# A change to a kernel

A Trainium2 kernel in raw Bass. Each change is traced through the code before it is run; then its result is given, and at the end why.

## The inputs

From the reference program:

~~~python
D_MODEL = 1024
BATCH = 1
SEQ = 256
DEPTH = 2
CTX_LEN = 256
GRID_W = 64
CHUNK = 128
BRANCH_W = 512
N_BRANCH = 3
N_HEADS_RWKV = 8
HEAD_DIM_RWKV = BRANCH_W // N_HEADS_RWKV
DECAY_LORA = 64
AAA_LORA = 64
MV_LORA = 32
GATE_LORA = 128
N_HEADS_RET = 4
HEAD_DIM_RET = BRANCH_W // N_HEADS_RET
N_HEADS_HGRN = 4
HEAD_DIM_HGRN = BRANCH_W // N_HEADS_HGRN
D_FF = 4 * D_MODEL
ROPE_BASE = 10000.0
NORM_EPS = 1e-6
RWKV_LN_EPS = 64e-5
L2_EPS = 1e-12
RWKV_SIZES = (BRANCH_W, BRANCH_W, BRANCH_W, DECAY_LORA, DECAY_LORA, AAA_LORA, AAA_LORA, GATE_LORA)
N_RWKV_IN = 3 * BRANCH_W + 2 * DECAY_LORA + 2 * AAA_LORA + GATE_LORA
N_RET_IN = 4 * BRANCH_W
N_HGRN_IN = 5 * BRANCH_W
N_GATE_IN = N_BRANCH * D_MODEL
N_IN = N_RWKV_IN + N_RET_IN + N_HGRN_IN + N_GATE_IN
kernel_name = 'hybrid_rwkv7_retnet_hgrn2_prefix_dit'
~~~

The reference program's inputs, by name, type and shape:

~~~text
x: float32 [1, 256, 1024]
c: float32 [1, 1024]
ctx: float32 [1, 256, 1024]
c_ctx: float32 [1024]
ada_w: float32 [2, 1024, 6144]
ada_b: float32 [2, 6144]
norm1_w: float32 [2, 1024]
norm2_w: float32 [2, 1024]
w_in: float32 [2, 1024, 9600]
rwkv_mu: float32 [2, 1920]
rwkv_w0: float32 [2, 2, 512]
rwkv_w_up: float32 [2, 2, 64, 512]
rwkv_a0: float32 [2, 2, 512]
rwkv_a_up: float32 [2, 2, 64, 512]
rwkv_g_up: float32 [2, 128, 512]
rwkv_k_k: float32 [2, 512]
rwkv_k_a: float32 [2, 512]
rwkv_r_k: float32 [2, 512]
rwkv_lnx_w: float32 [2, 512]
rwkv_lnx_b: float32 [2, 512]
rwkv_v0: float32 [1, 512]
rwkv_v_down: float32 [1, 1024, 32]
rwkv_v_up: float32 [1, 32, 512]
ret_decay: float32 [2, 2, 4]
hgrn_lb: float32 [2, 2, 512]
hgrn_norm_w: float32 [2, 512]
w_branch: float32 [2, 3, 512, 1024]
w_out: float32 [2, 1024, 1024]
mlp_w1: float32 [2, 1024, 4096]
mlp_w2: float32 [2, 4096, 1024]
final_norm_w: float32 [1024]
~~~

## The kernel

This version passes the check below. Parts that the changes do not touch are left out, as marked.

~~~python
import numpy as np
import concourse.bass as bass
import concourse.mybir as mybir
from contextlib import ExitStack
F32 = mybir.dt.float32
F32R = mybir.dt.float32r
U32 = mybir.dt.uint32
ALU = mybir.AluOpType
ACT = mybir.ActivationFunctionType
P = 128
D = 1024
KT = D // P
N = 512
NC = 256
L = 2
BW = 512
NT = BW // P
C = 64
M = N // C
FF = 4 * D
GRID = 64
# ... lines 22 to 28 stand in the diff
K_STRICT, K_INCL, K_LEV = 512, 640, 768
K_HLEV = 1152
# ... lines 31 to 51 left out
RT_A = 11264
RT_CS, RT_LAG, RT_STRIP = 10240, 14336, 16640
RT_QK, RT_V, RT_O, RT_ROT = 19712, 21760, 23808, 25344
RW_D = [4096, 11776]
RW_SCR, RW_KK, RW_SQ, RW_KS, RW_VT = 19456, 21504, 22016, 22528, 23040
RW_RKV, RW_SMALL, RW_W, RW_VD = 23552, 25088, 26624, 28928
(KR, BT, KTI, LT, TT, ABT, MT, AKT, RR, YK, BTT, KTT, WW) = (
    0, 1024, 1536, 2048, 2560, 3072, 3584, 4096, 4608, 5120, 6144, 6656, 7168)
HG_F, HG_Q, HG_K, HG_A, HG_V, HG_T = 6144, 10240, 14336, 18432, 24576, 26624
# ... lines 61 to 75 stand in the diff
    out += [("ret", l, c, j) for c in range(NT) for j in range(3)]
    out += [("small", l, j) for j in range(3 if l == 0 else 4)]
    out += [("rw", l, c, j) for c in range(NT) for j in (1, 0, 2)]
    out += [("hf", l, h, j) for h in range(4) for j in range(4)]
    return out + [("hi", l, q) for q in range(4)]
def split_order(l):
    out = mixer_order(l)
    for f in range(KT):
        out += [("ga", l, f, b) for b in range(3)] + [("br", l, f, 0), ("br", l, f, 2)]
# ... lines 85 to 88 left out
def schedule_slots():
    out = []
    def ada(*place):
        for what in ADA_AT.get(place, ()):
            if what is not None:
                out.extend(("ada", *what, q) for q in range(4))
    for l in range(L):
        ada("start", l)
        for key in split_order(l):
            out.append(key)
            if key[0] == "ret" and key[3] == 1:
                ada("rk", l, key[2])
# ... lines 101 to 108 stand in the diff
        self.sem, self.name, self.log, self.known, self.n = ctx.enter_context(nc.semaphore(name)), name, log, known, 0
    def step(self, key=None, by=1):
        self.n += by
        if key is not None:
            self.also(key)
        return by
    def also(self, key):
        assert key not in self.log, key
        self.log[key] = (self.name, self.n)
    def at(self, *key):
        if self.known is None:
            return 1
        name, n = self.known[key]
        assert name == self.name, (key, name, self.name)
        return n
# ... lines 124 to 126 left out
        self.loaded, self.held, self.where, self.before = loaded, held, {}, []
# ... lines 128 to 130 left out
        self.before = sorted({self.held[i] for i in range(b, b + self.width) if i in self.held}, key=str)
# ... lines 132 to 136 left out
        drained = [self.known[("drained", *key)] for key in self.before]
# ... lines 138 to 141 left out
def build_program(nc, known, wts, wsm, vec, con, rcon, xin, xscr, vscr, out):
    log = {}
    with ExitStack() as ctx:
        place = {}
        def sb(name, shape, dt=F32):
            t = ctx.enter_context(nc.sbuf_tensor(name, shape, dt))
            place[name] = nc.sbuf_base - 4 * int(np.prod(shape[1:]))
            return t
        ring = sb("weight_ring", [P, RING, SLOT])
        high = sb("weights_high", [P, HIGHS, SLOT], F32R)
        hT = sb("normed", [P, KT, N])
        normed_hi = sb("normed_high", [P, KT, N], F32R)
        vfirst = sb("v_first", [P, NT, N])
# ... lines 155 to 162 stand in the diff
        ring_r = same_place("weight_ring", "weight_ring_parts", [P, RING, SLOT])
# ... lines 164 to 178 left out
        mid_filled, out_filled = counter("mid_filled"), counter("out_filled")
        vec_cond, act_cond = counter("vec_cond"), counter("act_cond")
        vec_norm, act_norm = counter("vec_norm"), counter("act_norm")
        vec_ret, act_ret, pool_ret = counter("vec_ret"), counter("act_ret"), counter("pool_ret")
        vec_rwkv, act_rwkv, pool_rwkv = counter("vec_rwkv"), counter("act_rwkv"), counter("pool_rwkv")
# ... lines 184 to 186 left out
        weights = [counter(f"weights_{i}") for i in range(RING)]
        loaded_vectors, loaded_x = counter("loaded_vectors"), counter("loaded_x")
        loaded_constants = counter("loaded_constants")
        loaded_ret_constants, loaded_small_weights = counter("loaded_ret_constants"), counter("loaded_small_weights")
# ... lines 191 to 206 left out
        split_at = {key: i for i, key in enumerate(splits)}
        def wk(off, n=N):
            return work[:, off:off + n]
# ... lines 210 to 226 left out
        def by_blocks(at, other, b, n, within=1):
# ... lines 228 to 231 left out
            return [(0, 0, NC), (1, NC, N)] if l < L - 1 else [(1, NC, N)]
        def rspan(l):
            s = live(l)
            return s[0][1], s[-1][2]
        def first_query(l):
            lo = rspan(l)[0]
            return lo, N - lo, lo // C
        def ada_steps(rows, what):
# ... lines 240 to 243 left out
        ret_order = [("P", 0), ("R", 0), ("P", 1), ("A", 0), ("R", 1), ("O", 0), ("P", 2), ("A", 1), ("N", 0), ("R", 2),
                     ("O", 1), ("P", 3), ("A", 2), ("N", 1), ("R", 3), ("O", 2), ("A", 3), ("N", 2), ("O", 3), ("N", 3)]
# ... lines 246 to 255 left out
        def _(eng):
            mm = nc.tensor.matmul
            def slot(*key):
                i = slot_at[key]
                eng.wait_ge(weights[i % RING].sem, 16 * (i // RING + 1))
                return ring[:, i % RING, :]
# ... lines 262 to 323 left out
            def norm(l, which):
# ... lines 325 to 331 left out
                mm(ps[:, 0:t1 - t0], ones, work[:, TN + 2560:TN + 2560 + t1 - t0], start=True, stop=True).then_inc(
                    out_filled.sem, out_filled.step(("squares summed", l, which)))
            rows = []
            def modulation(*place):
                for what in ADA_AT.get(place, ()):
                    finished = ada_steps(rows, what)
                    if what is not None:
# ... lines 339 to 350 stand in the diff
                        ps = outb.fill("ada columns", *before)
                        for free in outb.freed():
                            eng.wait_ge(*free)
                        for j in range(4):
                            last = mm(ps[:, 2 * j:2 * j + 2], wk(ROWS2 + P * j, P), kcol(K_SEL, 2), start=True, stop=True)
                        last.then_inc(out_filled.sem, out_filled.step(("ada columns", *before)))
            eng.wait_ge(loaded_vectors.sem, loaded_vectors.at("vectors"))
            eng.wait_ge(act_cond.sem, act_cond.at("cond silu"))
            for l in range(L):
# ... lines 360 to 365 left out
                for what, c in ret_order:
                    qk = RT_QK + 1024 * (c % 2)
                    A = RT_A + 1536 * (c % 2)
# ... lines 369 to 394 left out
                        eng.wait_ge(vec_ret.sem, vec_ret.at("drained", "rA", l, c, 2))
                        eng.wait_ge(act_ret.sem, act_ret.at("drained", "rv tile", l, 3))
# ... lines 397 to 431 left out
                        eng.wait_ge(act_rwkv.sem, act_rwkv.at("drained", "small", l, 3))
# ... lines 433 to 480 left out
                        eng.wait_ge(act_rwkv.sem, act_rwkv.at("drained", "vT", l, c))
# ... lines 482 to 490 left out
                                eng.wait_ge(vec_rwkv.sem, vec_rwkv.at("drained", "l1", l, c, d))
                            else:
                                eng.wait_ge(vec_rwkv.sem, vec_rwkv.at("drained", "dT", l, c, d, j - 1))
# ... lines 494 to 499 left out
                            eng.wait_ge(act_rwkv.sem, act_rwkv.at("drained", "Z", l, c, d, j))
                            if j > 1:
                                eng.wait_ge(vec_rwkv.sem, vec_rwkv.at("drained", "dR", l, c, d, j - 1))
# ... lines 503 to 515 left out
                        eng.wait_ge(vec_rwkv.sem, vec_rwkv.at("drained", "dR", l, c, d, 5))
# ... lines 517 to 522 left out
                        eng.wait_ge(act_rwkv.sem, act_rwkv.at("drained", "uk", l, c, d))
# ... lines 524 to 541 left out
                                    eng.wait_ge(vec_rwkv.sem, vec_rwkv.at("S", l, c, d, i))
                                if i == 1:
                                    eng.wait_ge(vec_rwkv.sem, vec_rwkv.at("drained", "pt", l, c, d))
# ... lines 545 to 559 left out
                                eng.wait_ge(vec_rwkv.sem, vec_rwkv.at("S", l, c, d, i))
# ... lines 561 to 564 left out
                                eng.wait_ge(vec_rwkv.sem, vec_rwkv.at("drained", "rr", l, c, d))
# ... lines 566 to 577 left out
                                last.then_inc(out_filled.sem, out_filled.step(("O", l, c, d)))
# ... lines 579 to 625 left out
                def hout(h):
                    eng.wait_ge(act_hgrn.sem, act_hgrn.at("drained", "hl", l, h, 7))
                    eng.wait_ge(act_hgrn.sem, act_hgrn.at("drained", "hl", l, h, 8))
                    if h == 0:
                        eng.wait_ge(act_hgrn.sem, act_hgrn.at("drained", "hi tile", l, 3))
# ... lines 631 to 633 left out
                    A = HG_A + 1536 * h
# ... lines 635 to 653 left out
                for h in range(4):
# ... lines 655 to 658 left out
                    mm(ps[:, 0:w], ones, wk(HG_T + 512 + 512 * (h % 2))[:, lo:N], start=True, stop=True).then_inc(
                        mid_filled.sem, mid_filled.step(("hN", l, h)))
                t0, t1 = rspan(l)
                eng.wait_ge(act_hgrn.sem, act_hgrn.at("drained", "hf", l, 3, 3))
                for f in range(KT):
                    for b in range(3):
                        gate = split("ga", l, f, b)
                        ps = dense.fill("ga", l, f, b)
                        for free in dense.freed():
                            eng.wait_ge(*free)
# ... lines 669 to 676 stand in the diff
                        ps = dense.fill("br", l, f, b)
# ... lines 678 to 719 left out
        def _(eng):
            tt, ts, stt, cp = (nc.vector.tensor_tensor, nc.vector.tensor_scalar, nc.vector.scalar_tensor_tensor,
# ... lines 722 to 731 left out
                        vec_hgrn.sem, vec_hgrn.step(("drained", "hd", l, h) if half else None))
# ... lines 733 to 786 left out
            def weights_low(upto):
                while split_low[0] < upto:
                    n = split_low[0]
                    split_low[0] += 1
                    i = slot_at[splits[n]]
                    o = slice(0, slot_size(splits[n]))
                    eng.wait_ge(weights[i % RING].sem, 16 * (i // RING + 1))
                    eng.wait_ge(act_split.sem, act_split.at("weights high", n))
                    tt(ring_r[:, i % RING, o], ring[:, i % RING, o], high[:, n % HIGHS, o].bitcast(F32), ALU.subtract).then_inc(
# ... lines 796 to 802 stand in the diff
            t = [dcol(D_TMP + 8 * i, 8) for i in range(4)]
# ... lines 804 to 810 left out
            tt(t[3], t[1], t[2], ALU.add).then_inc(vec_cond.sem, vec_cond.step())
# ... lines 812 to 827 left out
            def modulation(*place):
                for what in ADA_AT.get(place, ()):
                    for l_, a in ada_steps(rows, what):
                        eng.wait_ge(out_filled.sem, out_filled.at("ada columns", l_, a))
                        ps = outb.get("ada columns", l_, a)[:, 0:8].rearrange("p (j s) -> p j s", s=2)
                        bias = pcol(l_, "adab", 4 * a, 4).rearrange("p (j s) -> p j s", s=1).broadcast_to([P, 4, 2])
                        tt(mods[l_][:, 4 * a:4 * a + 4, :], ps, bias, ALU.add).then_inc(vec_cond.sem, vec_cond.step(("drained", "ada columns", l_, a)))
                        eng.wait_ge(vec_cond.sem, vec_cond.n)
# ... lines 836 to 840 left out
            eng.wait_ge(loaded_constants.sem, loaded_constants.at("constants"))
            for l in range(L):
# ... lines 843 to 845 left out
                ts(dcol(D_HMU, 15), pcol(l, "mu", 0, 15), 0.5, None, ALU.mult).then_inc(vec_cond.sem, vec_cond.step())
                eng.wait_ge(vec_cond.sem, vec_cond.n)
                ts(dcol(D_QMU, 15), pcol(l, "mu", 0, 15), 0.25, None, ALU.mult).then_inc(vec_cond.sem, vec_cond.step())
                eng.wait_ge(vec_cond.sem, vec_cond.n)
                ts(dcol(D_OMU, 15), pcol(l, "mu", 0, 15), -1.0, 1.0, ALU.mult, ALU.add).then_inc(vec_cond.sem, vec_cond.step())
                eng.wait_ge(vec_cond.sem, vec_cond.n)
                ts(dcol(D_OMKA, 4), pcol(l, "ka", 0, 4), -1.0, 1.0, ALU.mult, ALU.add).then_inc(vec_cond.sem, vec_cond.step())
                eng.wait_ge(vec_cond.sem, vec_cond.n)
                eng.wait_ge(act_cond.sem, act_cond.at("ret decay exp", l))
                ts(dcol(D_LG, 8), dcol(D_LG, 8), -1.0, None, ALU.mult).then_inc(vec_cond.sem, vec_cond.step(("vectors derived", l)))
# ... lines 856 to 858 left out
                        add_squares(l, 1, k)
# ... lines 860 to 876 stand in the diff
                    if what == "P":
# ... lines 878 to 883 stand in the diff
                            rot, x_ = wk(RT_ROT + 1024 * (c % 2) + 512 * i)[:, t0:N], wk(qk + 512 * i)[:, t0:N]
                            tt(rot, rot, wk(RT_CS + 512)[:, t0:N], ALU.mult).then_inc(vec_ret.sem, vec_ret.step())
                            eng.wait_ge(vec_ret.sem, vec_ret.n)
                            tt(x_, x_, wk(RT_CS)[:, t0:N], ALU.mult).then_inc(vec_ret.sem, vec_ret.step())
                            eng.wait_ge(vec_ret.sem, vec_ret.n)
# ... lines 889 to 894 stand in the diff
                            if lo == 0:
                                eng.wait_ge(mid_filled.sem, mid_filled.at("rA", l, c, i))
                                ps = mid.get("rA", l, c, i)
                                tt(wk(A + 512 * i, 256), ps[:, 0:256], wk(S + 128 - 128 * i, 256), ALU.mult).then_inc(vec_ret.sem, vec_ret.step())
                                eng.wait_ge(vec_ret.sem, vec_ret.n)
# ... lines 900 to 903 left out
                            tt(wk(A + 512 * i + 256, 256), ps, wk(S + 384 + 128 - 128 * i, 256),
                                        ALU.mult).then_inc(vec_ret.sem, vec_ret.step())
                            if lo == 0:
                                vec_ret.also(("drained", "rA", l, c, i))
                            elif i == 1:
                                vec_ret.also(("drained", "rA", l, c, 0))
# ... lines 910 to 914 left out
                                        wk(S + 128 - 128 * i, 256), ALU.mult).then_inc(vec_ret.sem, vec_ret.step(("drained", "rA", l, c, 2) if i else None))
# ... lines 916 to 924 left out
                        eng.wait_ge(act_ret.sem, act_ret.at("drained", "rg", l, c))
# ... lines 926 to 928 left out
                def mix(i, dst, key):
# ... lines 930 to 934 left out
                    tt(sides.rearrange("p (r t) -> p r t", t=GRID), grid[:, 1:5, 0:64], grid[:, 1:5, 2:66], ALU.add).then_inc(
# ... lines 936 to 938 left out
                    stt(dst[:, NC:N], sides, dcol(D_QMU + i), dst[:, NC:N], ALU.mult, ALU.add).then_inc(vec_rwkv.sem, vec_rwkv.step())
                    eng.wait_ge(vec_rwkv.sem, vec_rwkv.n)
                    eng.wait_ge(pool_rwkv.sem, pool_rwkv.at("neighbours", l, i))
                    if ctx:
                        stt(dst[:, 0:NC], wk(raw + 654, NC), dcol(D_HMU + i), dst[:, 0:NC], ALU.mult, ALU.add).then_inc(vec_rwkv.sem, vec_rwkv.step())
                        eng.wait_ge(vec_rwkv.sem, vec_rwkv.n)
                    stt(dst[:, NC:N], wk(raw + 654 + NC, NC), dcol(D_QMU + i), dst[:, NC:N], ALU.mult, ALU.add).then_inc(vec_rwkv.sem, vec_rwkv.step(key))
                    eng.wait_ge(vec_rwkv.sem, vec_rwkv.n)
                eng.wait_ge(x_saved.sem, x_saved.at("x saved", l))
                weights_low(split_at["small", l, 2] + 1)
                for j in range(3):
                    mix(12 + j, wk(RW_SMALL + 512 * j), ("mixed", l, 12 + j))
                    weights_low(split_at["small", l, j] + HIGHS + 1)
                if l > 0:
                    weights_low(split_at["small", l, 3] + HIGHS + 1)
                for c in range(NT):
                    r, k = wk(RW_RKV), wk(RW_RKV + 512)
                    vv = vfirst[:, c, :] if l == 0 else wk(RW_RKV + 1024)
                    def decay_sums(d):
# ... lines 958 to 961 left out
                        nc.vector.tensor_tensor_scan(G, msk, sg, 0.0, ALU.mult, ALU.add).then_inc(vec_rwkv.sem, vec_rwkv.step(("decay sums", l, c, d)))
                        eng.wait_ge(vec_rwkv.sem, vec_rwkv.n)
                    mix(4 + c, k, ("mixed", l, 4 + c))
                    ts(wk(RW_KK), k, pcol(l, "kk", c), None, ALU.mult).then_inc(vec_rwkv.sem, vec_rwkv.step(("kk raw", l, c)))
# ... lines 966 to 1000 left out
                    def values():
# ... lines 1002 to 1028 left out
                        tt(chunks(B + ABT, m0=m0), ps[:, m0:, 64:128], over_chunks(kcol(K_INCL + 64 * d, 64), 64, m0), ALU.mult).then_inc(vec_rwkv.sem, vec_rwkv.step(("drained", "gb", l, c, d)))
# ... lines 1030 to 1038 left out
                        tt(chunks(B + AKT, m0=m0), ps[:, m0:, 64:128], over_chunks(kcol(K_INCL + 64 * d, 64), 64, m0), ALU.mult).then_inc(vec_rwkv.sem, vec_rwkv.step(("drained", "gk", l, c, d)))
# ... lines 1040 to 1048 left out
                                    ALU.subtract).then_inc(vec_rwkv.sem, vec_rwkv.step(("drained", "l1", l, c, d)))
# ... lines 1050 to 1057 left out
                                tt(wk(B + o), wk(B + o), mid.get(n, l, c, d, j), ALU.subtract).then_inc(vec_rwkv.sem, vec_rwkv.step(("drained", n, l, c, d, j)))
                                eng.wait_ge(vec_rwkv.sem, vec_rwkv.n)
                        if j == 2:
                            stt(ks, ks, pcol(l, "rk", c), r[:, lo:N], ALU.mult, ALU.mult).then_inc(vec_rwkv.sem, vec_rwkv.step(("bonus terms", l, c)))
# ... lines 1062 to 1073 left out
                                    ALU.add).then_inc(vec_rwkv.sem, vec_rwkv.step(("drained", "pt", l, c, d)))
# ... lines 1075 to 1082 left out
                                        work[:, B + WW + e:B + WW + e + 1], None, ALU.mult).then_inc(vec_rwkv.sem, vec_rwkv.step(("S", l, c, d, i + 1)))
                            eng.wait_ge(vec_rwkv.sem, vec_rwkv.n)
                            vec_rwkv.also(("drained", "dS", l, c, d, i))
                    eng.wait_ge(out_filled.sem, out_filled.at("O", l, c, 0))
                    cp(wk(RW_SCR)[:, lo:N], outb.get("O", l, c, 0)[:, lo:N]).then_inc(vec_rwkv.sem, vec_rwkv.step(("drained", "O", l, c, 0)))
                    eng.wait_ge(vec_rwkv.sem, vec_rwkv.n)
                    eng.wait_ge(out_filled.sem, out_filled.at("O", l, c, 1))
                    tt(wk(RW_SCR)[:, lo:N], wk(RW_SCR)[:, lo:N], outb.get("O", l, c, 1)[:, lo:N], ALU.add).then_inc(vec_rwkv.sem, vec_rwkv.step(("drained", "O", l, c, 1)))
# ... lines 1091 to 1105 left out
                    eng.wait_ge(big_filled.sem, big_filled.at("gate", l, c))
                    tt(wk(Y[0] + 512 * c)[:, lo:N], wk(RW_SCR)[:, lo:N], big.get("gate", l, c)[:, 0:w], ALU.mult).then_inc(vec_rwkv.sem, vec_rwkv.step(("drained", "gate", l, c)))
# ... lines 1108 to 1156 left out
                hgrn_tail(l, 3)
# ... lines 1158 to 1164 stand in the diff
                    tt(merged_lo[:, f, t0:t1], wk(MG + 512 * f)[:, t0:t1], merged_hi[:, f, t0:t1].bitcast(F32), ALU.subtract).then_inc(
                        vec_merge.sem, vec_merge.step(("merged split", l, f)))
                    eng.wait_ge(vec_merge.sem, vec_merge.n)
                for f in range(KT):
                    mg = wk(MG + 512 * f)[:, t0:t1]
                    weights_low(split_at["ga", l, f, 2] + HIGHS)
                    for b in range(3):
                        eng.wait_ge(dense_filled.sem, dense_filled.at("br", l, f, b))
                        eng.wait_ge(act_merge.sem, act_merge.at("drained", "ga", l, f, b))
# ... lines 1174 to 1177 left out
                        if b:
                            tt(mg, mg, o, ALU.add).then_inc(vec_merge.sem, vec_merge.step(("merged", l, f) if b == 2 else None))
# ... lines 1180 to 1204 left out
                            vec_mlp.sem, vec_mlp.step(("drained", "m1", l, f)))
# ... lines 1206 to 1219 left out
        def _(eng):
# ... lines 1221 to 1224 left out
            eng.dma_start(kc[:, :], con).then_inc(loaded_constants.sem, loaded_constants.step(("constants",), 16))
# ... lines 1226 to 1231 left out
            def weights_high(upto):
                while split_high[0] < upto:
                    n = split_high[0]
                    split_high[0] += 1
                    i = slot_at[splits[n]]
                    o = slice(0, slot_size(splits[n]))
                    eng.wait_ge(weights[i % RING].sem, 16 * (i // RING + 1))
                    if n >= HIGHS:
                        done = filled_by(splits[n - HIGHS])
                        eng.wait_ge(done.sem, done.at(*last_use(splits[n - HIGHS])))
                    act(high[:, n % HIGHS, o], ring[:, i % RING, o], ACT.Copy).then_inc(
                        act_split.sem, act_split.step(("weights high", n)))
                    eng.wait_ge(act_split.sem, act_split.n)
# ... lines 1245 to 1255 left out
                        eng.wait_ge(vec_merge.sem, vec_merge.at("drained", "ot", l, k))
# ... lines 1257 to 1259 left out
                        eng.wait_ge(vec_mlp.sem, vec_mlp.at("drained", "m2", before, k))
# ... lines 1261 to 1285 left out
            def modulation(*place):
                for what in ADA_AT.get(place, ()):
                    if what is not None:
                        eng.wait_ge(mid_filled.sem, mid_filled.at("ada", *what))
                        if rows:
                            eng.wait_ge(out_filled.sem, out_filled.at("ada columns", *rows[-1]))
                        rows.append(what)
                        act(wk(ROWS2), mid.get("ada", *what), ACT.Copy).then_inc(
                            act_cond.sem, act_cond.step(("drained", "ada", *what)))
                        eng.wait_ge(act_cond.sem, act_cond.n)
# ... lines 1296 to 1305 left out
            for l in range(L):
# ... lines 1307 to 1321 left out
                for i in range(4):
                    act(wk(RT_V + 512 * i), dense.get("rv tile", l, i), ACT.Copy).then_inc(act_ret.sem, act_ret.step(("drained", "rv tile", l, i)))
                    eng.wait_ge(act_ret.sem, act_ret.n)
                for what, c in ret_order:
                    qk = RT_QK + 1024 * (c % 2)
                    if what == "P":
                        for i, n in enumerate(("rq", "rk")):
                            eng.wait_ge(dense_filled.sem, dense_filled.at(n, l, c))
                            t0 = lo if n == "rq" else 0
                            if c >= 2:
                                eng.wait_ge(vec_ret.sem, vec_ret.at("roped", l, c - 2))
                                eng.wait_ge(mid_filled.sem, mid_filled.at("rA", l, c - 2, 2))
                            act(wk(qk + 512 * i)[:, t0:N], dense.get(n, l, c)[:, 0:N - t0], ACT.Copy).then_inc(act_ret.sem, act_ret.step())
                            eng.wait_ge(act_ret.sem, act_ret.n)
                            for to, at, o in halves_swapped(c, i):
                                act(work[to, o + t0:o + N], dense.get(n, l, c)[at, 0:N - t0], ACT.Copy).then_inc(
                                    act_ret.sem, act_ret.step(("drained", n, l, c) if to.start else None))
                                eng.wait_ge(act_ret.sem, act_ret.n)
                            weights_high(split_at["ret", l, c, i] + HIGHS + 1)
                        if c == 0:
                            eng.wait_ge(loaded_ret_constants.sem, loaded_ret_constants.at("ret constants", l))
                            lg = lambda dd, h: dcol(D_LG + 4 * dd + h)
                            for h in range(4):
                                S, E = RT_STRIP + 768 * h, RT_A + 768 * h
                                act(wk(S, 384), wk(RT_LAG, 384), ACT.Exp, scale=lg(0, h)).then_inc(act_ret.sem, act_ret.step())
                                eng.wait_ge(act_ret.sem, act_ret.n)
                                act(wk(E, 384), wk(RT_LAG + 384, 384), ACT.Exp, scale=lg(1, h)).then_inc(act_ret.sem, act_ret.step())
                                eng.wait_ge(act_ret.sem, act_ret.n)
                                act(wk(S + 384, 384), wk(RT_LAG + 1536, 384), ACT.Exp, scale=lg(0, h)).then_inc(act_ret.sem, act_ret.step())
                                eng.wait_ge(act_ret.sem, act_ret.n)
                                act(wk(E + 384, 384), wk(RT_LAG + 1920, 384), ACT.Exp, scale=lg(1, h)).then_inc(act_ret.sem, act_ret.step(("strip exps", l, h)))
                                eng.wait_ge(act_ret.sem, act_ret.n)
                        modulation("rk", l, c)
                        eng.wait_ge(dense_filled.sem, dense_filled.at("rg", l, c))
                        act(wk(Y[YR] + 512 * c)[:, lo:N], dense.get("rg", l, c)[:, 0:w], ACT.Silu).then_inc(act_ret.sem, act_ret.step(("drained", "rg", l, c)))
                        tables(LOG_EXP)
                        eng.wait_ge(act_ret.sem, act_ret.n)
                        weights_high(split_at["ret", l, c, 2] + HIGHS + 1)
                    if what == "N":
# ... lines 1361 to 1367 stand in the diff
                    t0 = 0 if wants_context(l, i) else lo
# ... lines 1369 to 1377 left out
                    act_rwkv.also(("own part", l, i))
# ... lines 1379 to 1381 left out
                eng.wait_ge(pool_rwkv.sem, pool_rwkv.at("pads rwkv", l, -1))
                for j in range(3):
                    eng.wait_ge(big_filled.sem, big_filled.at("small", l, j))
                    raw(12 + j, wk(RW_SMALL + 512 * j), big.get("small", l, j), ("drained", "small", l, j))
                    weights_high(split_at["small", l, j] + HIGHS + 1)
                if l > 0:
                    eng.wait_ge(big_filled.sem, big_filled.at("small", l, 3))
                    act(work[0:32, RW_VD:RW_VD + N], big.get("small", l, 3)[0:32, :], ACT.Copy).then_inc(act_rwkv.sem, act_rwkv.step(("drained", "small", l, 3)))
                    eng.wait_ge(act_rwkv.sem, act_rwkv.n)
                    weights_high(split_at["small", l, 3] + HIGHS + 1)
                eng.wait_ge(vec_rwkv.sem, vec_rwkv.at("mixed", l, 12))
                act(wk(RW_SMALL), wk(RW_SMALL), ACT.Tanh).then_inc(act_rwkv.sem, act_rwkv.step())
                eng.wait_ge(act_rwkv.sem, act_rwkv.n)
                eng.wait_ge(vec_rwkv.sem, vec_rwkv.at("mixed", l, 14))
                act(wk(RW_SMALL + 1024)[:, lo:N], wk(RW_SMALL + 1024)[:, lo:N], ACT.Sigmoid).then_inc(act_rwkv.sem, act_rwkv.step(("small ready", l)))
                eng.wait_ge(act_rwkv.sem, act_rwkv.n)
                for c in range(NT):
# ... lines 1399 to 1453 left out
                    for j in range(1, 6):
# ... lines 1455 to 1461 left out
                        if j > 3:
                            weights_high(split_at["rw", l, c, 2] + j - 2)
# ... lines 1464 to 1468 left out
                    weights_high(split_at["rw", l, c, 2] + 4)
                    eng.wait_ge(big_filled.sem, big_filled.at("var", l, c))
# ... lines 1471 to 1477 stand in the diff
                    if what == "P" and i == 1 and h[0] == 4:
                        weights_high(split_at["hi", l, h[1]] + HIGHS + 1)
# ... lines 1480 to 1484 left out
                    elif what == "P" and i == 1:
# ... lines 1486 to 1511 left out
                        weights_high(split_at["hf", l, h, dd] + HIGHS + 1)
                    elif what == "S" and i < 8:
                        j = i
                        if j < 7:
# ... lines 1516 to 1518 left out
                                eng.wait_ge(mid_filled.sem, mid_filled.at("hl", l, h, j - 2))
# ... lines 1520 to 1525 stand in the diff
                                by_blocks(HG_K + 512 * h + lo, 2048 + b, b, w), ACT.Copy).then_inc(
                                    act_hgrn.sem, act_hgrn.step(("level keys", l, h, j)))
                            eng.wait_ge(act_hgrn.sem, act_hgrn.n)
                    elif what == "S":
                        j = i - 1
                        A = HG_A + 1536 * h
                        eng.wait_ge(mid_filled.sem, mid_filled.at("hl", l, h, j))
                        ps = mid.get("hl", l, h, j)
                        if j == 7:
                            for i, o in enumerate((128, 512, 1152, 1280)):
                                if i < lo // P:
                                    continue
                                act(wk(A + o, P), ps[:, P * i:P * i + P], ACT.Copy).then_inc(act_hgrn.sem, act_hgrn.step(("drained", "hl", l, h, 7) if i == 3 else None))
# ... lines 1539 to 1558 left out
                for f in range(KT):
                    for b in range(3):
                        i = 3 * f + b
                        eng.wait_ge(dense_filled.sem, dense_filled.at("ga", l, f, b))
                        if i >= 3:
                            eng.wait_ge(vec_merge.sem, vec_merge.at("drained", "br", l, (i - 3) // 3, (i - 3) % 3))
                        act(work[:, MG_T + 512 * (i % 3):MG_T + 512 * (i % 3) + n],
                                     dense.get("ga", l, f, b)[:, 0:n], ACT.Sigmoid).then_inc(act_merge.sem, act_merge.step(("drained", "ga", l, f, b)))
                        eng.wait_ge(act_merge.sem, act_merge.n)
                        if i == 3 * KT - 1:
# ... lines 1569 to 1576 stand in the diff
                    weights_high(split_at["br", l, f, 2] + HIGHS)
                merged_high(KT - 1)
# ... lines 1579 to 1599 left out
        def _(eng):
            tt = nc.gpsimd.tensor_tensor
            eng.wait_ge(loaded_constants.sem, loaded_constants.at("constants"))
            for l in range(L):
# ... lines 1604 to 1621 left out
                def neighbours(i):
                    eng.wait_ge(act_rwkv.sem, act_rwkv.at("raw", l, i))
                    S = RW_SCR + 654
# ... lines 1625 to 1716 left out
        def _(eng):
            for i, key in enumerate(slots):
# ... lines 1719 to 1723 left out
                eng.dma_start(ring[:, i % RING, 0:n], wts[i][:, 0:n]).then_inc(weights[i % RING].sem, weights[i % RING].step(None, 16))
# ... lines 1725 to 1731 left out
def slot_size(key):
# ... lines 1733 to 1739 stand in the diff
def wsm_up(work, wcol):
    return work[0:32, RW_W + 1792 + wcol.start:RW_W + 1792 + wcol.stop]
# ... lines 1742 to 1753 left out
def scores_diag(work, h):
    A = HG_A + 1536 * h
# ... lines 1756 to 1758 left out
def constants():
# ... lines 1760 to 1787 left out
def lay_out(inp):
# ... lines 1789 to 1792 left out
    rw = np.cumsum([0, BW, BW, BW, 128, 128, 128])
# ... lines 1794 to 1828 left out
    small = np.zeros((L, P, 2304), np.float32)
# ... lines 1830 to 1849 left out
    cond = np.stack([inp["c_ctx"], inp["c"][0]])
# ... lines 1851 to 1874 left out
~~~

## The check

Each version is built for the chip and then run in the instruction-level simulator with its race detector on. The run must end, and the outputs must be finite and agree with the reference within bounds. A version can fail by a data race, a semaphore race, a deadlock, NaN or inf, wrong values, a read of memory that it has not written, or a refusal by the build. The simulator fills memory that was never written with NaN and refuses most reads of bytes that still belong to an earlier tile.

## Change 1, to the kernel above

~~~diff
--- before.py
+++ after.py
@@ -22,7 +22,7 @@
 ROWS = (N - NC) // GRID
 SLOT = KT * P
 RING = 6
-HIGHS = 3
+HIGHS = 4
 AHEAD = 3
 DECAY = float(np.exp(-0.5))
 K_ID, K_ONE, K_BONE = 0, 128, 256
@@ -61,15 +61,15 @@
 GATE_HI, MG_HI, MG, Y_HI, MG_T = 6144, 10240, 14336, 18432, 24576
 HID_HI, HID_LO, NORMED_HI, HID_T = 0, 10240, 14336, 18432
 WORK = 29440
+COND = RW_W + 1536
 ROWS2 = 28928
 ADA_AT = {
     ("start", 0): [(0, 0), (0, 1), (0, 2), (0, 3), None],
-    ("rk", 0, 0): [(0, 4)], ("rk", 0, 1): [(0, 5)], ("rk", 0, 2): [(0, 6)],
-    ("kk", 0, 0): [(0, 7)], ("values", 0, 0): [(0, 8)], ("level1", 0, 0): [(0, 9)], ("level3", 0, 0): [(0, 10)],
-    ("kk", 0, 1): [(0, 11)], ("values", 0, 1): [(1, 0)], ("level1", 0, 1): [(1, 1)], ("level3", 0, 1): [(1, 2)],
-    ("kk", 0, 2): [(1, 3)], ("values", 0, 2): [(1, 4)], ("level1", 0, 2): [(1, 5)], ("level3", 0, 2): [(1, 6)],
-    ("kk", 0, 3): [(1, 7)], ("values", 0, 3): [(1, 8)], ("level1", 0, 3): [(1, 9)], ("level3", 0, 3): [(1, 10)],
-    ("out", 0): [(1, 11), None],
+    ("rk", 0, 0): [(0, 4)], ("rk", 0, 1): [(0, 5)], ("rk", 0, 2): [(0, 6)], ("rk", 0, 3): [(0, 7)],
+    ("kk", 0, 0): [(0, 8)], ("values", 0, 0): [(0, 9)], ("level1", 0, 0): [(0, 10)], ("level3", 0, 0): [(0, 11)],
+    ("kk", 0, 1): [(1, 0)], ("values", 0, 1): [(1, 1)], ("level1", 0, 1): [(1, 2)], ("level3", 0, 1): [(1, 3)],
+    ("kk", 0, 2): [(1, 4)], ("values", 0, 2): [(1, 5)], ("level1", 0, 2): [(1, 6)], ("level3", 0, 2): [(1, 7)],
+    ("kk", 0, 3): [(1, 8)], ("values", 0, 3): [(1, 9)], ("level1", 0, 3): [(1, 10)], ("level3", 0, 3): [(1, 11), None],
 }
 def mixer_order(l):
     out = [("rv", l, q) for q in range(4)]
@@ -101,8 +101,6 @@
             if key[0] == "rw" and key[3] == 2:
                 for name in ("kk", "values", "level1", "level3"):
                     ada(name, l, key[2])
-            if key == ("ga", l, 0, 2):
-                ada("out", l)
     return out
 class Steps:
     def __init__(self, ctx, nc, name, log, known):
@@ -155,8 +153,8 @@
         kc = sb("constants", [P, NCONST])
         par = sb("vectors", [P, NPAR])
         der = sb("derived", [P, NDER])
-        cond = sb("condition_columns", [P, KT * 32])
         work = sb("work", [P, WORK])
+        cond = work[:, COND:COND + 32 * KT]
         psum = ctx.enter_context(nc.psum_tensor("psum", [P, 4096], F32))
         def same_place(of, name, shape, at=0):
             return nc.alloc_sbuf_tensor_at(name, shape, F32R, offset=place[of] + 4 * at)
@@ -339,12 +337,14 @@
                         ps = mid.fill("ada", *what)
                         for free in mid.freed():
                             eng.wait_ge(*free)
-                        s = [slot("ada", *what, q) for q in range(4)]
-                        for k in range(KT):
-                            g = 32 * (k % 4)
-                            last = mm(ps[g:g + 32, :], cond[:, 32 * k:32 * k + 32], s[k // 2][:, BW * (k % 2):BW * (k % 2) + BW],
-                                      start=(k < 4), stop=(k >= 4))
-                        last.then_inc(mid_filled.sem, mid_filled.step(("ada", *what)))
+                        for q in range(4):
+                            s = slot("ada", *what, q)
+                            for k in (2 * q, 2 * q + 1):
+                                g = 32 * (k % 4)
+                                last = mm(ps[g:g + 32, :], cond[:, 32 * k:32 * k + 32], s[:, BW * (k % 2):BW * (k % 2) + BW],
+                                          start=(k < 4), stop=(k >= 4))
+                            last.then_inc(mid_filled.sem, mid_filled.step(("ada", *what, q)))
+                        mid_filled.also(("ada", *what))
                     for before in finished:
                         eng.wait_ge(loaded_constants.sem, loaded_constants.at("constants"))
                         eng.wait_ge(act_cond.sem, act_cond.at("drained", "ada", *before))
@@ -669,8 +669,6 @@
                         for k in range(KT):
                             last = rounded(ps[:, 0:w], gate, (normed_hi[:, k, t0:t1], hT_r[:, k, t0:t1]), k, k == 0, k == KT - 1)
                         last.then_inc(dense_filled.sem, dense_filled.step(("ga", l, f, b)))
-                    if f == 0:
-                        modulation("out", l)
                     for b in range(3):
                         if b != 1:
                             branch = split("br", l, f, b)
@@ -796,7 +794,7 @@
                         vec_split.sem, vec_split.step(("weights split", n)))
                     eng.wait_ge(vec_split.sem, vec_split.n)
             split_low = [0]
-            nc.vector.memset(cond[:, :], 0.0).then_inc(vec_cond.sem, vec_cond.step(("columns clear",)))
+            nc.vector.memset(cond, 0.0).then_inc(vec_cond.sem, vec_cond.step(("columns clear",)))
             eng.wait_ge(vec_cond.sem, vec_cond.n)
             eng.wait_ge(loaded_vectors.sem, loaded_vectors.at("vectors"))
             lbs = [pcol(l, "lb", 0, 8) for l in range(L)]
@@ -860,17 +858,6 @@
                 weights_low(split_at["rv", l, 2])
                 tail(l, 1)
                 weights_low(split_at["ret", l, 0, 1] + 1)
-                for h in range(4):
-                    S = RT_STRIP + 768 * h
-                    eng.wait_ge(act_ret.sem, act_ret.at("strip exps", l, h))
-                    tt(wk(S, 384), wk(S, 384), wk(RT_LAG + 768, 384), ALU.mult).then_inc(vec_ret.sem, vec_ret.step())
-                    eng.wait_ge(vec_ret.sem, vec_ret.n)
-                    tt(wk(RT_A + 768 * h, 384), wk(RT_A + 768 * h, 384), wk(RT_LAG + 1152, 384), ALU.mult).then_inc(vec_ret.sem, vec_ret.step())
-                    eng.wait_ge(vec_ret.sem, vec_ret.n)
-                    tt(wk(S, 768), wk(S, 768), wk(RT_A + 768 * h, 768), ALU.add).then_inc(vec_ret.sem, vec_ret.step())
-                    eng.wait_ge(vec_ret.sem, vec_ret.n)
-                    ts(wk(S, 768), wk(S, 768), float(P) ** -0.5, None, ALU.mult).then_inc(vec_ret.sem, vec_ret.step(("strip", l, h)))
-                    eng.wait_ge(vec_ret.sem, vec_ret.n)
                 for what, c in ret_order:
                     qk = RT_QK + 1024 * (c % 2)
                     A = RT_A + 1536 * (c % 2)
@@ -878,6 +865,8 @@
                         weights_low(split_at["ret", l, c, 2] + 1)
                         modulation("rk", l, c)
                     if what == "R":
+                        if c == 0:
+                            eng.wait_ge(loaded_ret_constants.sem, loaded_ret_constants.at("ret constants", l))
                         for i, n in enumerate(("rq", "rk")):
                             eng.wait_ge(act_ret.sem, act_ret.at("drained", n, l, c))
                             t0 = lo if n == "rq" else 0
@@ -889,6 +878,18 @@
                             tt(x_, x_, rot, ALU.add).then_inc(vec_ret.sem, vec_ret.step(("roped", l, c) if i else None))
                             eng.wait_ge(vec_ret.sem, vec_ret.n)
                             weights_low(split_at["ret", l, c, i] + HIGHS + 1)
+                    if (what, c) == ("A", 0):
+                        for h in range(4):
+                            S = RT_STRIP + 768 * h
+                            eng.wait_ge(act_ret.sem, act_ret.at("strip exps", l, h))
+                            tt(wk(S, 384), wk(S, 384), wk(RT_LAG + 768, 384), ALU.mult).then_inc(vec_ret.sem, vec_ret.step())
+                            eng.wait_ge(vec_ret.sem, vec_ret.n)
+                            tt(wk(RT_A + 768 * h, 384), wk(RT_A + 768 * h, 384), wk(RT_LAG + 1152, 384), ALU.mult).then_inc(vec_ret.sem, vec_ret.step())
+                            eng.wait_ge(vec_ret.sem, vec_ret.n)
+                            tt(wk(S, 768), wk(S, 768), wk(RT_A + 768 * h, 768), ALU.add).then_inc(vec_ret.sem, vec_ret.step())
+                            eng.wait_ge(vec_ret.sem, vec_ret.n)
+                            ts(wk(S, 768), wk(S, 768), float(P) ** -0.5, None, ALU.mult).then_inc(vec_ret.sem, vec_ret.step(("strip", l, h)))
+                            eng.wait_ge(vec_ret.sem, vec_ret.n)
                     if what == "A":
                         S = RT_STRIP + 768 * c
                         for i in range(2):
@@ -1158,7 +1159,6 @@
                 for b in range(3):
                     for k in range(NT):
                         branch_low(b, k)
-                modulation("out", l)
                 norm_scale(l, D_WS2, 32, "n2")
                 def merged_low(f):
                     eng.wait_ge(act_merge.sem, act_merge.at("merged high", l, f))
@@ -1361,7 +1361,8 @@
                         eng.wait_ge(dense_filled.sem, dense_filled.at("rN", l, c))
                         rsqrt(act_ret, wk(RT_O + 1024)[:, lo:N], dense.get("rN", l, c)[:, 0:w], 1.0 / P, "rms", ("ret rms", l, c), ("drained", "rN", l, c))
                 eng.wait_ge(vec_ret.sem, vec_ret.at("ret y", l, 3))
-                eng.dma_start(wk(RW_W, 2304), wsm[l]).then_inc(loaded_small_weights.sem, loaded_small_weights.step(("small weights", l), 16))
+                n = 1536 if l == 0 else 2304
+                eng.dma_start(wk(RW_W, n), wsm[l][:, 0:n]).then_inc(loaded_small_weights.sem, loaded_small_weights.step(("small weights", l), 16))
                 def raw(i, dst, ps, key):
                     if i != 12:
                         eng.wait_ge(vec_rwkv.sem, vec_rwkv.at("mixed", l, last_mixed[0]))
@@ -1471,7 +1472,7 @@
                     rsqrt(act_rwkv, wk(RW_SCR + 1024)[:, lo:N], big.get("var", l, c)[:, 0:w], 1.0 / 64, "ln", ("rwkv rms", l, c),
                           ("drained", "var", l, c))
                     tables(SIGMOID)
-                eng.wait_ge(vec_rwkv.sem, vec_rwkv.at("drained", "gate", l, 3))
+                eng.wait_ge(vec_rwkv.sem, vec_rwkv.at("drained", "O", l, 3, 1))
                 if l == 0:
                     eng.dma_start(vscr, vfirst[:, :, :]).then_inc(v_saved.sem, v_saved.step(("v first saved",), 16))
                 for what, h, i in hgrn_order():
@@ -1520,6 +1521,8 @@
                             elif h > 1:
                                 eng.wait_ge(mid_filled.sem, mid_filled.at("hl", l, h - 2, 6 - j))
                             b = 1 << j
+                            if h == 0 and j == 0:
+                                eng.wait_ge(vec_rwkv.sem, vec_rwkv.at("drained", "gate", l, 3))
                             if l == 0 and h == 0 and j == 0:
                                 eng.wait_ge(v_saved.sem, v_saved.at("v first saved"))
                             act(key_mix[:, h % 2, j % 2, lo:N].rearrange("p (n s b) -> p n s b", s=2, b=b),
@@ -1569,8 +1572,6 @@
                             tables(LOG_EXP)
                             eng.dma_start(work[:, X:X + KT * N], xscr).then_inc(x_back.sem, x_back.step(("x back", l), 16))
                         weights_high(split_at["ga", l, f, b] + HIGHS)
-                    if f == 0:
-                        modulation("out", l)
                     weights_high(split_at["br", l, f, 2] + HIGHS - 1)
                     if f > 0:
                         merged_high(f - 1)
@@ -1733,7 +1734,7 @@
     return NT * P if key[0] == "br" and key[3] == 2 else SLOT
 def last_use(key):
     kind, l, *i = key
-    return {"ada": lambda: ("ada", l, i[0]), "ret": lambda: (("rq", "rk", "rg")[i[1]], l, i[0]), "rv": lambda: ("rv", l, *i),
+    return {"ada": lambda: ("ada", l, *i), "ret": lambda: (("rq", "rk", "rg")[i[1]], l, i[0]), "rv": lambda: ("rv", l, *i),
             "small": lambda: ("small", l, *i), "rw": lambda: ("rkv", l, *i), "hi": lambda: ("hi", l, *i),
             "hf": lambda: ("hf", l, *i), "ga": lambda: ("ga", l, *i), "br": lambda: ("br", l, i[0], i[1] or 1),
             "out": lambda: ("ot", l, *i), "m1": lambda: ("m1", l, *i), "m2": lambda: ("m2", l, *i)}[kind]()
~~~

### Trace

1. The diff in order.
 - `HIGHS` 3 to 4: buffer `high`, the `n % HIGHS` indices, and every `... + HIGHS + 1` bound on ACT and DVE.
 - `COND = RW_W + 1536` = 28160.
 - `ADA_AT` loses place `out` and gains `("rk", 0, 3)`; every rwkv place moves one entry on.
 - `schedule_slots` drops `ada("out", l)`.
 - `cond` becomes columns 28160:28416 of `work`.
 - PE ada: one `mid_filled` increment per quarter, plus an alias for the whole.
 - `modulation("out", l)` leaves PE, DVE and ACT.
 - The memset takes `cond` directly.
 - The DVE strip block moves from before the ret loop to `("A", 0)`; R of chunk 0 gains a wait on `loaded_ret_constants`.
 - The small-weight DMA takes 1536 columns for layer 0.
 - The ACT wait before HGRN becomes `O` (3, 1) instead of `gate` 3; the gate wait moves to the first `key_mix` write.
 - `last_use` of an ada slot becomes per quarter.

2. Space. `high` grows by 4096 bytes per partition and the separate `cond` frees 1024, so the net is +3072. The printed part is work 117760, ring 24576, high 16384, hT 16384, normed_hi 16384, vfirst 8192: 199680 bytes. `NCONST`, `NPAR` and `NDER` are left out, so the total cannot be formed. No verdict rests on it.

3. Does anything overwrite `cond` while PE needs it? It occupies 28160:28416. `RT_ROT` ends at 25344 + 2048 = 27392. The layer 0 DMA covers 26624:28160, ending exactly at `cond`. `ROWS2` starts at 28928. The last ada use is `("level3", 0, 3)`, before `O` of chunk 3 on PE. `wsm_up` reads from 28416 upward; what columns 1536:1792 of `wsm` hold is left out. No printed line writes over `cond` in its life.

4. Strip move. The four removed `strip exps` waits travel with the block. The removed early position also ordered DVE behind ACT's wait on `loaded_ret_constants`; R of chunk 0 reads `RT_CS`, and its new wait closes that. DVE's first use of the strips is in `A` 0, directly below the moved block, on the same engine and with a `vec_ret` wait after each write. Chunk 0's `A` writes `RT_A:RT_A+1536`, over the strip halves at 11264 to 14336, and the strips for all four heads are finished before that. Chunk 1's `A` comes later too.

5. HGRN wait. `RW_SCR` (19456:21504) is read by DVE up to `gate`. ACT writes of `HG_A` 18432:19968 come in S steps, after the key-level writes. The wait on `gate` sits at h == 0, j == 0. P steps on ACT need `hf` tiles from PE; their exact writes and `hgrn_order` are left out. The early `HG_F` and `HG_Q` range, 6144:14336, lies in `RW_D`, whose PE readers end with the O fill. Open only where lines are missing.

6. The per-quarter ada semaphore: `last_use` gives `("ada", l, a, q)`, and PE steps exactly that key, `mid_filled.step(("ada", *what, q))`. The whole key is the alias at the last quarter. The ada values per quarter still start at k < 4 (quarters 0 and 1) and stop at k >= 4; each row group g gets k and k + 4, in order. Sound.

7. Now `HIGHS` as a look-ahead. ACT's `weights_high(upto)` handles every n below `upto` and waits `weights[i % RING]` for `16 * (i // RING + 1)`, with i the ring slot of split n. `RING` is 6, so slot i can be loaded only after slot i − 6 has been consumed (the loader's wait is in left-out lines, but `last_use` and the six buffers exist for that). Ada slots lie between split slots, so four splits ahead may be many slots ahead. Does any call now reach over too many?

8. First trips: ret chunk 0, rq at slot s. Slots: rq s, rk s+1, ada s+2..s+5, rg s+6, next rq s+7, next rk s+8. Bound `split_at + 5` reaches next rk, s+8, which needs s+2, ada quarter 0. PE reaches it right after rk, and the new per-quarter increment releases it. For rk at r, the call reaches next rg at r+12, needing r+6, next rq. PE gets there if a `dense` bank is free; the number of `dense` banks is left out. With two banks, chunk 2 would already be in doubt because `rN` 0 also takes one; not needed for the finding.

9. Last ret trip: rg of chunk 3 plus 4 reaches small 0, 1, 2 and `("rw", 0, 0, 1)`, all consecutive slots. Closed by `out += [("small", l, j) for j in range(3 if l == 0 else 4)]`, which has no ada between.

10. Small loop, layer 0. `for j in range(3)` ends with `weights_high(split_at["small", l, j] + HIGHS + 1)`. Take j = 2, small 2 at split m, slot s. By `mixer_order`, m+1, m+2, m+3 are `("rw", 0, 0, 1)`, `("rw", 0, 0, 0)`, `("rw", 0, 0, 2)`, at slots s+1..s+3. After key[3] == 2, `schedule_slots` emits `kk`, `values`, `level1`, `level3` for chunk 0, four slots each: (0, 8) at s+4..s+7, (0, 9) at s+8..s+11, (0, 10) at s+12..s+15, (0, 11) at s+16..s+19. Then `("rw", 0, 1, 1)`, split m+4, is slot s+20.
 With `HIGHS` = 3 the bound was m+4 exclusive: the last split handled was m+3, slot s+3. With 4 the bound is m+5, so n = m+4 and ACT waits for slot s+20 to be loaded.

11. Can slot s+20 load? It shares a ring buffer with s+14, quarter 2 of ada (0, 10), which PE runs at place `level1` of chunk 0. That step belongs to the rwkv chunk loop. PE's ada at `values`, (0, 9), is followed by `for before in finished`, with `eng.wait_ge(act_cond.sem, act_cond.at("drained", "ada", *before))`. `ada_steps` itself is left out, but the ACT side drains (0, 8) only in `modulation("kk", 0, 0)`, inside `for c in range(NT)`, later in ACT's program than the small loop.
 Independently, PE must get through chunk 0's earlier work, which needs ACT: `mix(4 + c, k, ...)` on DVE needs `raw` of index 4 from ACT; `raw` calls for chunk 0 also come after the small loop. DVE's mix of the small inputs needs `raw` 14, already given, but `small ready` (tanh, sigmoid) is also after the blocked call. So PE cannot reach `level1`.

12. Does another engine break the circle? The sync queue loads slots in `enumerate(slots)` order and stops no later than s+20. DVE's `weights_low(split_at["small", l, j] + HIGHS + 1)` waits on `act_split` for the same n and blocks too. ACT is one in-order queue, and the call is unconditional for l = 0. The rwkv calls `split_at["rw", l, c, 2] + 4` use a literal and did not grow; only the `HIGHS` form crosses the sixteen ada slots. The circle: ACT waits slot s+20, its loader waits PE's use of s+14, PE waits ACT's chunk 0 work.

13. Weighing. The circle in steps 10 to 12 holds on every schedule and comes before any rwkv output, and before HGRN, where the moved wait leaves a possible race unresolved. The `dense` question in step 8 would be the same kind of failure, met earlier. Space is unproved either way. The forecast is a deadlock in layer 0, at ACT's last small-tile look-ahead at the latest.

Verdict before the run: it deadlocks (chance of passing: 6 in 100).

### Result

The version deadlocked.

~~~text
DeadlockException: Deadlock detected!
simulate(): machine quiescent with 20 timeline(s) still parked — deadlock:
  Core 0: PE waits for ACT, ACT waits for SP, SP waits for PE.
  Core 0: PE is stuck at I-451 (Matmult, kernel.py:382): act_cond (Sem108) is 8 and must be >= 9. ACT I-24464 (Activation, kernel.py:1293) would add 1, but comes 3 instructions after I-24459, where ACT is stuck; 19 more instructions would add to it.
  Core 0: ACT is stuck at I-24459 (EventSemaphore, just before kernel.py:1242): weights_4 (Sem129) is 96 and must be >= 112. SP I-29845 (DMACopy, kernel.py:1725) would add 16, but SP is stuck at it; 63 more instructions would add to it.
  Core 0: SP is stuck at I-29845 (DMACopy, kernel.py:1725): dense_filled (Sem102) is 10 and must be >= 11. PE I-487 (Matmult, kernel.py:268) would add 1, but comes 32 instructions after I-451, where PE is stuck; 309 more instr
~~~

## Trying a fix

ACT waits for `weights_4` at 112, which is slot 40, `("ret", 0, 2, 2)`. The call after `rk` of chunk 1 now reaches it through `HIGHS` 4, before `modulation("rk", 0, 1)`. SP loads slot 40 only after slot 34, `rq` 2. PE stands earlier, likely filling a `mid` bank in `A` 0, and waits for ACT's copy of ada (0, 5). Step 8 gave these slots but suspected `dense`; the first block is this `act_cond` wait. A repair must keep each look-ahead within slots PE can release without ACT's later work. Two further calls break that, besides the one after `rk`, which breaks it in chunk 2 too: `rg` of chunk 2 reaches slot 47 because of the new `("rk", 0, 3)`, needing `rq` 3, whose low weights likely wait behind `N` 0; small 2 reaches the slot of step 10. The matching DVE bounds shrink too.

~~~diff
--- before.py
+++ after.py
@@ -878,5 +878,5 @@
                             tt(x_, x_, rot, ALU.add).then_inc(vec_ret.sem, vec_ret.step(("roped", l, c) if i else None))
                             eng.wait_ge(vec_ret.sem, vec_ret.n)
-                            weights_low(split_at["ret", l, c, i] + HIGHS + 1)
+                            weights_low(split_at["ret", l, c, i] + HIGHS + 1 - i)
                     if (what, c) == ("A", 0):
                         for h in range(4):
@@ -950,5 +950,5 @@
                 for j in range(3):
                     mix(12 + j, wk(RW_SMALL + 512 * j), ("mixed", l, 12 + j))
-                    weights_low(split_at["small", l, j] + HIGHS + 1)
+                    weights_low(min(split_at["small", l, j] + HIGHS + 1, split_at["rw", l, 0, 2] + 1))
                 if l > 0:
                     weights_low(split_at["small", l, 3] + HIGHS + 1)
@@ -1338,5 +1338,5 @@
                                     act_ret.sem, act_ret.step(("drained", n, l, c) if to.start else None))
                                 eng.wait_ge(act_ret.sem, act_ret.n)
-                            weights_high(split_at["ret", l, c, i] + HIGHS + 1)
+                            weights_high(split_at["ret", l, c, i] + HIGHS + 1 - i)
                         if c == 0:
                             eng.wait_ge(loaded_ret_constants.sem, loaded_ret_constants.at("ret constants", l))
@@ -1357,5 +1357,5 @@
                         tables(LOG_EXP)
                         eng.wait_ge(act_ret.sem, act_ret.n)
-                        weights_high(split_at["ret", l, c, 2] + HIGHS + 1)
+                        weights_high(split_at["ret", l, c, 2] + (HIGHS - 1 if (l, c) == (0, 2) else HIGHS + 1))
                     if what == "N":
                         eng.wait_ge(dense_filled.sem, dense_filled.at("rN", l, c))
@@ -1385,5 +1385,5 @@
                     eng.wait_ge(big_filled.sem, big_filled.at("small", l, j))
                     raw(12 + j, wk(RW_SMALL + 512 * j), big.get("small", l, j), ("drained", "small", l, j))
-                    weights_high(split_at["small", l, j] + HIGHS + 1)
+                    weights_high(min(split_at["small", l, j] + HIGHS + 1, split_at["rw", l, 0, 2] + 1))
                 if l > 0:
                     eng.wait_ge(big_filled.sem, big_filled.at("small", l, 3))
~~~

After `rk` the bound stops at the split already reached after `rq`, so ACT gets to the ada copy. After `rg` of chunk 2 it stops at slot 42, and small 2 stops at slot 53, whose predecessors PE has finished. The four buffers and the other longer bounds stay. Hidden DVE bounds that use `HIGHS`, the place of `cond`, and the moved HGRN wait can still hold a second fault, so a pass is only moderately likely. Chance of passing: 62 in 100.

The patched version passed the check.

The run confirms that the patched version ends with matching values; it was not run on a chip. The `rk` bound on ACT cures the reported fault at its source. The message puts no DVE wait in the circle, and no run shows that the matching DVE bound was needed. Both bounds give up one split of look-ahead after `rk`, in chunks 0 and 3 and in layer 1 too. The text before the patch says that `rg` of chunk 2 "reaches slot 47". That is one slot short: split 12 + 5 gives n = 16, small 0 at slot 48, which needs slot 42, `rk` 3; slot 47 is passed on the way. "Two further calls break that" is an inference, not shown: no run tested the `rg` 2 and small 2 hunks alone, and the `rg` one leans on left-out lines, as does "filling a `mid` bank".

## Why change 1 failed

A look-ahead may wait only for a slot whose predecessor PE can use without anything ACT issues after that call. The rule comes from the code and the message. With `HIGHS = 3` the same call ended at n = 11, slot 35, which replaces slot 29, quarter 0 of ada (0, 5). Before the change its loader waited for the whole of (0, 5), which PE fills right after `rk` 1, ahead of A 0. A chip would hang too: the Trainium skill's page on debugging hangs lists unsatisfiable semaphore waits as a cause.

The trace in hindsight. The forecast of a deadlock was right. Steps 10 to 12 gave small tile 2 as the latest place, and the run stopped earlier, after `rk` 1. Step 8 had the deciding arithmetic (r+12 needs r+6) and then let it go.

False in step 8: "PE gets there if a `dense` bank is free". For r = 28, A 0 and O 0 precede P 2 on PE, and PE stopped at an `act_cond` wait. Its remark on `rN` 0 does not bear on this call: `ret_order` places N 0 after P 2.

False in step 12: "only the `HIGHS` form crosses the sixteen ada slots". The call `split_at["rw", l, c, 2] + j - 2` with j = 4 already reaches `("rw", l, c + 1, 1)`, beyond the sixteen slots of chunk c. It did not grow, and it stands inside the chunk loop.

Steps 8 and 9 went from the first trips to the last and skipped `rg` 2. The new place `("rk", 0, 3)` moves `rg` 3 from slot 43 to slot 47, so that call now leans on `rq` 3 and, through small 0 at slot 48, on `rk` 3.

The small-tile circle recounts correctly (m+4, slot s+20, needing s+14), but no run reached it with the longer bound. The patched version caps that call, so its pass neither proves nor refutes the circle. Steps 2, 5 and 11 rested partly on left-out lines; the pass shows no fault in space or at the moved HGRN wait.

To carry over. When a look-ahead constant grows over a ring shared with interleaved loads, list for each call the furthest slot, the slot it replaces, and whether that slot's consumer needs anything the calling engine issues after the call. Do this at every call site and follow an unfavourable count through the consumer's program order, not only its bank supply.
